# A change to a kernel

A Trainium2 kernel in Tile. Each change is traced through the code before it is run; then its result is given, and at the end why.

## The inputs

From the reference program:

~~~python
D_MODEL = 2048
BATCH = 1
SEQ = 512
DEPTH = 1
POOL_WIDTH = D_MODEL // 2
POOL_WINDOWS = (2, 4, 8, 16)
POOL_GROUPS = len(POOL_WINDOWS)
POOL_GROUP_DIM = POOL_WIDTH // POOL_GROUPS
SB_HEAD_DIM = 128
SB_HEADS = (D_MODEL // 2) // SB_HEAD_DIM
SB_WIDTH = SB_HEADS * SB_HEAD_DIM
N_BRANCHES = 2
IN_WIDTH = POOL_WIDTH + 3 * SB_WIDTH + N_BRANCHES * D_MODEL
D_FF = 4 * D_MODEL
Q_BLOCK = 128
N_MOD = 6
EPS = 1e-6
kernel_name = "hybrid_pool_stickbreak_gated_block"
_drawn_inputs = setup_inputs
def setup_inputs(seed: int = 0) -> dict:
    key = jax.random.key(seed)
    ks = jax.random.split(key, 20)
    f32 = jnp.float32
    L = DEPTH
    def nrm(k, shape, fan_in, gain=1.0):
        return jax.random.normal(k, shape, f32) * (gain * fan_in ** -0.5)
    return {
        "x": jax.random.normal(ks[0], (BATCH, SEQ, D_MODEL), f32),
        "c": jax.random.normal(ks[1], (BATCH, D_MODEL), f32),
        "w_ada": nrm(ks[2], (L, D_MODEL, N_MOD * D_MODEL), D_MODEL, 0.5),
        "b_ada": 0.02 * jax.random.normal(ks[3], (L, N_MOD * D_MODEL), f32),
        "norm1_w": 1.0 + 0.05 * jax.random.normal(ks[4], (L, D_MODEL), f32),
        "w_in": nrm(ks[5], (L, D_MODEL, IN_WIDTH), D_MODEL),
        "q_norm_w": 1.0 + 0.05 * jax.random.normal(ks[6], (L, SB_HEAD_DIM), f32),
        "k_norm_w": 1.0 + 0.05 * jax.random.normal(ks[7], (L, SB_HEAD_DIM), f32),
        "w_pool": nrm(ks[8], (L, POOL_GROUPS, POOL_GROUP_DIM, POOL_GROUP_DIM), POOL_GROUP_DIM),
        "pool_scale": 1.0 + 0.1 * jax.random.normal(ks[9], (L, POOL_WIDTH), f32),
        "w_a_up": nrm(ks[10], (L, POOL_WIDTH, D_MODEL), POOL_WIDTH),
        "w_b_up": nrm(ks[11], (L, SB_WIDTH, D_MODEL), SB_WIDTH),
        "w_o": nrm(ks[12], (L, D_MODEL, D_MODEL), D_MODEL),
        "norm2_w": 1.0 + 0.05 * jax.random.normal(ks[13], (L, D_MODEL), f32),
        "w_ff1": nrm(ks[14], (L, D_MODEL, D_FF), D_MODEL),
        "w_ff2": nrm(ks[15], (L, D_FF, D_MODEL), D_FF),
    }
def setup_inputs(seed=0):
    import zlib
    import numpy as np
    out = dict(_drawn_inputs(seed))
    spreads = {}
    factors = {'norm1_w': 5.35, 'q_norm_w': 8.0, 'k_norm_w': 8.0, 'pool_scale': 3.803, 'norm2_w': 8.0}
    for name, (base, spread) in spreads.items():
        noise = np.random.default_rng([zlib.crc32(name.encode()), seed]).standard_normal(out[name].shape)
        drawn = base * np.exp(spread * noise) if base else spread * noise
        out[name] = __import__('jax').numpy.asarray(drawn.astype(out[name].dtype))
    for name, factor in factors.items():
        out[name] = (out[name] * factor).astype(out[name].dtype)
    return out
~~~

## The kernel

This version passes the check below. Parts that the changes do not touch are left out, as marked.

~~~python
import math
from collections import deque
from contextlib import ExitStack
import concourse.bass as bass
import concourse.tile as tile
from concourse import mybir
from concourse.masks import make_identity
from concourse._compat import with_exitstack
F32 = mybir.dt.float32
F32R = mybir.dt.float32r
AF = mybir.ActivationFunctionType
ALU = mybir.AluOpType
PSUM = bass.MemoryType.PSUM
P = 128
T = 512
D = 2048
KT = D // P
NT = T // P
NH = 8
HD = 128
EPS = 1e-6
WINDOWS = (2, 4, 8, 16)
Q0, K0, V0, GA0, GB0 = 1024, 2048, 3072, 4096, 6144
SLOTS = 65
RAW = 4
RX, SMALL = 8, 12
SPLIT = 5
AHEAD = 4
TAIL = 4
BLOCKS = (1, 1, 2, 2, 2, 2, 2, 2, 2)
EARLY = (0, 1, 1) + (0,) * 6
ON_PE = ((16, 16),) * 3 + ((12, 12),) + ((8, 12),) * 5
PLACES = (None,) + ((4, 6, 7, 2),) * 2 + ((4, 7, 10, 0),) * 6
STAGGER = 9
KEYS = 3
SECOND_V = 1
LATE = (9, 10), (11,), (12, 13, 14, 15)
def f(ap):
    return ap.bitcast(F32)
class Item:
    def __init__(self, go, load=None, prep=None, takes=None, frees=None, ticks=0, makes=None, uses=None):
        self.go, self.load, self.prep, self.takes, self.frees, self.ticks = go, load, prep, takes, frees, ticks
        one = int(go is not None and prep is not None)
        self.makes, self.uses = one if makes is None else makes, one if uses is None else uses
def loads_first(items, n):
    out = []
    for it in items:
        if it.load and len(out) < n:
            out.append(Item(None, it.load, takes=it.takes))
            it.load = it.takes = None
    return out
def spread(main, side, upto=1.0):
    out, n = [], max(1, int(len(main) * upto))
    done = 0
    for i, m in enumerate(main):
        out.append(m)
        want = min(len(side), -(-len(side) * (i + 1) // n))
        out += side[done:want]
        done = want
    return out + side[done:]
def pin_order(tc):
    last = {}
    for ins in list(tc.nc.cur_bb.bb.instructions):
        if type(ins).__name__.startswith("Bass"):
            continue
        if ins.engine in last:
            tc.add_manual_dep(ins, last[ins.engine].name,
                              mybir.DependencyInfo(mybir.DependencyClass.NoSync, mybir.DependencyReason.DATA),
                              reason="program order")
        last[ins.engine] = ins
@with_exitstack
def block_kernel(ctx: ExitStack, tc: tile.TileContext, x, c, w_ada, b_ada, norm1_w, w_in, q_norm_w,
# ... lines 73 to 77 left out
    const = ctx.enter_context(tc.tile_pool(name="const", bufs=1))
    dram = ctx.enter_context(tc.tile_pool(name="dram", bufs=1, space=bass.MemoryType.DRAM))
    front = ctx.enter_context(ExitStack())
    fconst = front.enter_context(tc.tile_pool(name="fconst", bufs=1))
    wp = front.enter_context(tc.tile_pool(name="wp", bufs=RAW))
    sl = front.enter_context(tc.tile_pool(name="sl", bufs=SLOTS))
    acc = front.enter_context(tc.tile_pool(name="acc", bufs=4, space=PSUM))
    misc = front.enter_context(tc.tile_pool(name="misc", bufs=1, space=PSUM))
    count = [0]
    def name_of(name):
        count[0] += 1
        return f"{name}_{count[0]}"
    def slot(dtype=F32, name="t"):
        return sl.tile([P, T], dtype, tag="slot", name=name_of(name))
    turn = [0]
    def accum():
        turn[0] += 1
        more = phase["banks"]
        if turn[0] % (4 + more) < 4:
            return acc.tile([P, T], F32, tag="acc", name=name_of("ps"))
        return ps_pool().tile([P, T], F32, tag=phase["tag"], name=name_of("ps"))
    def misc_ps():
        return misc.tile([P, T], F32, tag="misc", name=name_of("pm"))
    def split_into(src, hi, lo, scale=None):
        if scale is None:
            nc.scalar.activation(hi, src, AF.Copy)
            nc.vector.tensor_tensor(lo, src, f(hi), op=ALU.subtract)
        else:
            nc.scalar.activation(hi, src, AF.Copy, scale=scale)
            nc.vector.scalar_tensor_tensor(lo, src, scale, f(hi), op0=ALU.mult, op1=ALU.subtract)
    def split(src, name="s", scale=None):
        hi, lo = slot(F32R, name + "h"), slot(F32R, name + "l")
        split_into(src, hi, lo, scale)
        return hi, lo
    def newton(v, r, t):
        nc.vector.tensor_tensor(t, v, r, op=ALU.mult)
        nc.vector.scalar_tensor_tensor(t, t, -0.5, r, op0=ALU.mult, op1=ALU.mult)
        nc.vector.scalar_tensor_tensor(r, t, 1.5, r, op0=ALU.add, op1=ALU.mult)
    def rsqrt_table(v, r):
        nc.scalar.activation(r, v, AF.Ln)
        nc.scalar.activation(r, r, AF.Exp, scale=-0.5)
    ident = const.tile([P, P], F32, name="ident")
    make_identity(nc, ident)
    ones = fconst.tile([P, P], F32, name="ones")
    nc.gpsimd.memset(ones, 1.0)
    ones_r = fconst.tile([P, P], F32R, name="ones_r")
    nc.vector.tensor_copy(ones_r, ones)
    tri_f = fconst.tile([P, P], F32, name="tri_f")
    nc.gpsimd.affine_select(out=tri_f, in_=ones, pattern=[[-1, P]], compare_op=ALU.is_gt, fill=0.0,
                            base=0, channel_multiplier=1)
    tri = fconst.tile([P, P], F32R, name="tri")
    nc.vector.tensor_copy(tri, tri_f)
    low = fconst.tile([P, P], F32R, name="low")
    nc.vector.tensor_tensor(low, ones, tri_f, op=ALU.subtract)
    rcount = fconst.tile([P, 16], F32, name="rcount")
# ... lines 133 to 135 left out
    def open_pools(sb=None, ps=None, banks=0, tag="more"):
        phase["banks"], phase["tag"], turn[0] = banks, tag, 0
        for kind, args in (("sb", sb), ("ps", ps)):
            if phase[kind] is not None:
                phase[kind][0].close()
                phase[kind] = None
            if args is not None:
                name, bufs = args
                stack = ExitStack()
                kw = {} if kind == "sb" else {"space": PSUM}
                phase[kind] = (stack, stack.enter_context(tc.tile_pool(name=name, bufs=bufs, **kw)))
    def sb_pool():
        return phase["sb"][1]
    def ps_pool():
        return phase["ps"][1]
    open_pools(("rx", RX), ("st", 3), 1, "st")
    def start_ps():
        return ps_pool().tile([P, T], F32, tag="st", name=name_of("st"))
# ... lines 154 to 167 left out
    vaT = fconst.tile([P, P], F32, name="vaT")
    cT = fconst.tile([P, 16], F32, name="cT")
    vbT = fconst.tile([P, 10], F32, name="vbT")
    baT, n1T, n2T = vaT[:, 0:96], vaT[:, 96:112], vaT[:, 112:128]
    psT = vbT[:, 2:10]
    sc = fconst.tile([P, KT], F32, name="sc")
    scz = fconst.tile([P, KT, 32], F32, name="scz")
    nc.gpsimd.memset(scz, 0.0)
    wqk = fconst.tile([P, 1], F32, name="wqk")
    def log_exp():
        nc.scalar.preload_act_table_set("natural_log_exp_and_others")
    def condition():
        pv = misc_ps()
        nc.tensor.transpose(pv[:, 0:16], vc[0:16, :], ident[0:16, 0:16])
        nc.vector.tensor_copy(cT, pv[:, 0:16])
        nc.scalar.activation(sc, cT, AF.Sigmoid)
        log_exp()
        nc.vector.tensor_tensor(sc, sc, cT, op=ALU.mult)
        nc.vector.tensor_copy(scz[:, :, 0:1], sc.rearrange("p (k o) -> p k o", o=1))
    def vectors():
        pv = misc_ps()
        nc.tensor.transpose(pv[:, 0:P], va, ident)
        nc.vector.tensor_copy(vaT, pv[:, 0:P])
        pv = misc_ps()
        nc.tensor.transpose(pv[:, 0:10], vb[0:10, :], ident[0:10, 0:10])
        nc.vector.tensor_copy(vbT, pv[:, 0:10])
        nc.vector.scalar_tensor_tensor(wqk, vbT[:, 0:1], 1.0 / math.sqrt(HD), vbT[:, 1:2],
                                       op0=ALU.mult, op1=ALU.mult)
    a1, sh1, a2, sh2 = (const.tile([P, KT], F32, name=n) for n in ("a1", "sh1", "a2", "sh2"))
    def rms_rows(ssq, name):
        rv, rr, rt = (const.tile([P, NT], F32, name=name + n) for n in "vrt")
# ... lines 199 to 209 left out
        yield pr
        rb = slot(name="rb")
        nc.vector.tensor_copy(rb, pr)
        yield rb
    raw_free = {"sl": 0, "wp": RAW, "rx": 0}
    def room(cell):
        for pool in ("sl", "wp", "rx") if cell["small"] else ("wp", "rx"):
            if raw_free[pool] > 0:
                return pool
    def load_raw(cell, w, k0, nk, c0, width):
        cell["pool"] = room(cell) or "wp"
        raw_free[cell["pool"]] -= 1
        if cell["pool"] == "sl":
            raw = cell["raw"] = slot(name="raw")
        else:
            pool = wp if cell["pool"] == "wp" else sb_pool()
            raw = cell["raw"] = pool.tile([P, 2 * T], F32, tag="raw", name=name_of("raw"))
# ... lines 227 to 232 left out
    def split_tiles():
        return (wp.tile([P, T], F32R, tag="whi", name=name_of("whi"), bufs=SPLIT),
                wp.tile([P, T], F32R, tag="wlo", name=name_of("wlo"), bufs=SPLIT))
    def products(ps, lh, ll, rh, rl, start, stop, **kw):
        nc.tensor.matmul(ps, lhsT=lh, rhs=rh, start=start, stop=False, **kw)
        nc.tensor.matmul(ps, lhsT=lh, rhs=rl, start=False, stop=False, **kw)
        nc.tensor.matmul(ps, lhsT=ll, rhs=rh, start=False, stop=stop, **kw)
    def group(w, c0, act, evac, k_lo, k_hi, w_k0=0, token_major=False, ticks=1, tail=1):
        cells = {}
        ps, items = [None] * 4, []
        for k0 in range(k_lo, k_hi, 2):
            nk = min(2, k_hi - k0)
            cell = {"small": nk == 1}
            def load(k0=k0, nk=nk, cell=cell):
                load_raw(cell, w, w_k0 + k0, nk, c0, T)
            for kk in range(nk):
                def prep(kk=kk, cell=cell):
                    cell[kk] = split_tiles()
                    split_into(cell["raw"][:, kk * T:(kk + 1) * T], *cell[kk])
                def go(k=k0 + kk, kk=kk, cell=cell):
                    cells[k] = cell[kk]
                    if k_hi - tail <= k < k_hi - 1:
                        return
                    last = k == k_hi - 1
                    for i in range(4):
                        if ps[i] is None:
                            ps[i] = accum()
                        cols = slice(i * P, (i + 1) * P)
                        for q in range(k_hi - tail, k_hi) if last else (k,):
                            (wh, wl), (ah, al) = cells[q], act[q]
                            if token_major:
                                products(ps[i], ah[:, cols], al[:, cols], wh, wl, q == k_lo, q == k_hi - 1)
                            else:
                                products(ps[i], wh[:, cols], wl[:, cols], ah, al, q == k_lo, q == k_hi - 1)
                        if last:
                            evac(i, ps[i])
                uses = tail if k0 + kk == k_hi - 1 else 1 if k0 + kk < k_hi - tail else 0
                items.append(Item(go, load if kk == 0 else None, prep, cell if kk == 0 else None,
                                  cell if kk == nk - 1 else None, ticks, uses=uses))
        return items
    def block_group(w, c0, act, evac, k0, nk, token_major):
        cell = {"small": nk == 1}
        def load():
            load_raw(cell, w, k0, nk, c0, T)
        def prep():
            for kk in range(nk):
                cell[kk] = split_tiles()
                split_into(cell["raw"][:, kk * T:(kk + 1) * T], *cell[kk])
        def go(i):
            ps, cols = accum(), slice(i * P, (i + 1) * P)
            for kk in range(nk):
                (wh, wl), (ah, al) = cell[kk], act[k0 + kk]
                if token_major:
                    products(ps, ah[:, cols], al[:, cols], wh, wl, kk == 0, kk == nk - 1)
                else:
                    products(ps, wh[:, cols], wl[:, cols], ah, al, kk == 0, kk == nk - 1)
            evac(i, ps)
        return ([Item(lambda: go(0), load, prep, cell, cell, makes=nk, uses=0)]
                + [Item(lambda i=i: go(i)) for i in (1, 2)] + [Item(lambda: go(3), uses=nk)])
    def do(fn, *args):
        return Item(lambda: fn(*args))
    def ada(section, k0, nk, finish, on_pe=0, extra=None):
        width = nk * P
        col0 = section * D + k0 * P
        per = (T if on_pe else 2 * T) // width
        st, items = {}, []
        for c0 in range(0, KT, per):
            cell = {"small": on_pe > 0}
            def load(c0=c0, cell=cell):
                load_raw(cell, w_ada, c0, per, col0, width)
            def go(c0=c0, cell=cell):
                if c0 == 0 and on_pe:
                    st["ps"] = start_ps()
                for k in range(c0, c0 + per):
                    raw = cell["raw"][:, (k - c0) * width:(k - c0 + 1) * width]
                    if k < on_pe:
                        j = k % 4
                        nc.tensor.matmul(st["ps"][32 * j:32 * (j + 1), 0:width], lhsT=scz[:, k, :], rhs=raw,
                                         start=k < 4, stop=k >= on_pe - 4, tile_position=(0, 32 * j),
                                         skip_group_check=True)
                        continue
                    if k == on_pe:
                        st["sum"] = slot(name="ada")
                    s = st["sum"][:, 0:width]
                    if k == 0:
                        nc.vector.tensor_scalar(s, raw, sc[:, 0:1], None, op0=ALU.mult)
                    else:
                        before = st["ps"][:, 0:width] if k == on_pe else s
                        nc.vector.scalar_tensor_tensor(s, raw, sc[:, k:k + 1], before, op0=ALU.mult, op1=ALU.add)
            if on_pe:
                items.append(Item(go, load, takes=cell, frees=cell))
            else:
                items.append(Item(None, load, go, takes=cell, frees=cell))
        if on_pe:
            def copy():
                if on_pe == KT:
                    st["sum"] = slot(name="ada")
                    nc.scalar.activation(st["sum"][:, 0:width], st["ps"][:, 0:width], AF.Copy)
            return items, [Item(copy)] + [Item(lambda fn=fn: fn(st)) for fn in finish]
        return items + [Item(None, extra if n == 0 else None, lambda fn=fn: fn(st))
                        for n, fn in enumerate(finish)]
    def ada_columns(section, k0, nk, dest, norm=None, on_pe=0):
        def finish(st):
            s, pr = st["sum"], misc_ps()
            for j in range(nk):
                nc.tensor.matmul(pr[:, j:j + 1], lhsT=s[:, j * P:(j + 1) * P], rhs=ones[:, 0:1],
                                 start=True, stop=True)
            bias = baT[:, section * KT + k0:section * KT + k0 + nk]
            o = dest[:, k0:k0 + nk]
            if norm is None:
                nc.vector.tensor_tensor(o, pr[:, 0:nk], bias, op=ALU.add)
            else:
                nc.vector.scalar_tensor_tensor(o, pr[:, 0:nk], 1.0, bias, op0=ALU.add, op1=ALU.add)
                nc.vector.tensor_tensor(o, o, norm[:, k0:k0 + nk], op=ALU.mult)
        return ada(section, k0, nk, ([] if on_pe else [lambda st: None]) + [finish], on_pe)
    def ada_rows(section, kb, dest):
        col0, cell = section * D + kb * T, {}
        def load():
            cell["b"] = slot(name="brow")
            nc.sync.dma_start(cell["b"][0:1, :], b_ada[col0:col0 + T].rearrange("(o n) -> o n", o=1))
        def parts(st):
            s = st["sum"]
            nc.vector.tensor_tensor(s[0:1, :], s[0:1, :], cell["b"][0:1, :], op=ALU.add)
            st["hi"], st["lo"] = split(s, "adr")
        def sums(st):
            pr = st["pr"] = misc_ps()
            nc.tensor.matmul(pr, lhsT=ones_r, rhs=st["hi"], start=True, stop=False)
            nc.tensor.matmul(pr, lhsT=ones_r, rhs=st["lo"], start=False, stop=True)
            dest[kb] = slot(name="gate")
            nc.scalar.activation(dest[kb], pr, AF.Copy)
        return ada(section, 4 * kb, 4, [parts, lambda st: None, lambda st: None, sums], extra=load)
    rowd = dram.tile([3, 4, T], F32, name="rowd")
    turned = const.tile([P, 2, KT], F32, name="turned")
    def ada_turned(section, kb):
        n, col0, cell = section - 3, section * D + kb * T, {}
        def load():
            cell["b"] = slot(name="brow")
            nc.sync.dma_start(cell["b"][0:1, :], b_ada[col0:col0 + T].rearrange("(o n) -> o n", o=1))
        def parts(st):
            s = st["sum"]
            if n == 2:
                nc.vector.tensor_tensor(s[0:1, :], s[0:1, :], cell["b"][0:1, :], op=ALU.add)
            st["hi"], st["lo"] = split(s, "adr")
        def sums(st):
            pr = misc_ps()
            nc.tensor.matmul(pr, lhsT=ones_r, rhs=st["hi"], start=True, stop=False)
            nc.tensor.matmul(pr, lhsT=ones_r, rhs=st["lo"], start=False, stop=True)
            nc.scalar.activation(st["sum"][0:1, :], pr[0:1, :], AF.Copy)
            nc.gpsimd.dma_start(rowd[n, kb:kb + 1, :], st["sum"][0:1, :])
            if n < 2:
                with nc.allow_non_contiguous_dma("a row onto partitions"):
                    nc.gpsimd.dma_start(turned[:, n, 4 * kb:4 * kb + 4], rowd[n, kb].rearrange("(a p) -> p a", p=P))
        return ada(section, 4 * kb, 4, [parts, lambda st: None, lambda st: None, sums],
                   extra=load if n == 2 else None)
    def second_columns():
        nc.vector.tensor_tensor(sh2, turned[:, 0, :], baT[:, 3 * KT:4 * KT], op=ALU.add)
        nc.vector.scalar_tensor_tensor(a2, turned[:, 1, :], 1.0, baT[:, 4 * KT:5 * KT], op0=ALU.add, op1=ALU.add)
        nc.vector.tensor_tensor(a2, a2, n2T, op=ALU.mult)
    side, waiting = [], deque()
    clock = {"now": 0, "next": 0}
    def tick():
        clock["now"] += 1
        if waiting and clock["now"] >= clock["next"] and waiting[0][0]():
            _, makers, gap = waiting.popleft()
            side.extend(m() for m in makers)
            clock["next"] = clock["now"] + gap
        for g in list(side):
            try:
                next(g)
            except StopIteration:
                side.remove(g)
    def drain():
        while side or waiting:
            tick()
    def each(fn, args):
        def steps():
            for a in args:
                fn(a)
                yield
        return steps()
    h = [None] * KT
    xT = [slot(name="xT") for _ in range(KT)]
    ssq = const.tile([P, NT, 4], F32, name="ssq")
    condition()
    norm = rms_rows(ssq, "n1")
    for half in range(2):
        ts = (2 * half, 2 * half + 1)
        cols = slice(half * 256, half * 256 + 256)
        for t in ts:
            for j in range(4):
                nc.scalar.activation(slot(name="junk"), xs[t][j], AF.Square, accum_out=ssq[:, t, j:j + 1])
        for k in range(0, KT, 2):
            if half and 4 <= k <= 8:
                next(norm)
# ... lines 427 to 438 left out
    def make_h(k):
        hh, hl = slot(F32R, "hh"), slot(F32R, "hl")
        nc.vector.scalar_tensor_tensor(xT[k], xT[k], a1[:, k:k + 1], rb[1], op0=ALU.mult, op1=ALU.mult)
        nc.scalar.activation(hh, xT[k], AF.Identity, bias=sh1[:, k:k + 1])
        yield
        nc.vector.scalar_tensor_tensor(hl, xT[k], sh1[:, k:k + 1], f(hh), op0=ALU.add, op1=ALU.subtract)
        h[k] = (hh, hl)
        yield
# ... lines 447 to 449 left out
    def add_up(tiles, b):
        def evac(i, ps):
            if b == 0:
                tiles[i] = slot(name="sum")
                nc.scalar.activation(tiles[i], ps, AF.Copy)
            else:
                nc.vector.tensor_tensor(tiles[i], ps, tiles[i], op=ALU.add)
        return evac
    raw_free.update(rx=RX, sl=SMALL)
    stream = []
    starts = [sum(BLOCKS[:b]) for b in range(len(BLOCKS))]
    def ada_block(b, main):
        k0, nk = starts[b], BLOCKS[b]
        g1, (copy1, end1) = ada_columns(1, k0, nk, a1, n1T, on_pe=ON_PE[b][0])
        g0, (copy0, end0) = ada_columns(0, k0, nk, sh1, on_pe=ON_PE[b][1])
        steps = [make_h(k) for k in range(k0, k0 + nk)]
        hs = [do(next, g) for _ in range(2) for g in steps]
        n1, e1, e0, early = PLACES[b] if main else (0, 0, 0, 0)
        return (loads_first(main, 4 if EARLY[b] else 0) + spread(main[:n1], g1) + [copy1] + spread(main[n1:e1], g0)
                + [end1, copy0] + main[e1:e0] + [end0] + hs[:early] + spread(main[e0:], hs[early:], 0.6))
    def row_sums():
        rb[1] = list(norm)[-1]
    stream += ada_block(0, [])
    stream[5:5] = [do(row_sums)]
    lead = len(stream)
    for b, (k0, nk) in enumerate(zip(starts, BLOCKS)):
# ... lines 476 to 479 left out
    OFF = (0, 512, 1024, 896)
# ... lines 481 to 485 left out
    def put(store, key):
        store[key] = [None] * 4
        def evac(i, ps):
            store[key][i] = slot(name="pr")
            nc.scalar.activation(store[key][i], ps, AF.Copy)
        return evac
    def split_v(g):
        vs[g] = [None] * NT
        def one(i):
            vs[g][i] = split(vraw[g][i], "v")
        return each(one, range(NT))
    def keys(p):
        st = kq[p] = {"k": [None, None]}
        kv, rk, kt = (const.tile([P, 8], F32, name=f"{n}{p}") for n in ("kv", "rk", "kt"))
        for i in range(2):
            sq = slot(name="ksq")
            nc.scalar.activation(sq, qk[p][2 + i], AF.Square)
            yield
            pk = misc_ps()
            for s in range(NT):
                nc.tensor.matmul(pk[:, s:s + 1], lhsT=sq[:, s * P:(s + 1) * P], rhs=ones[:, 0:1],
                                 start=True, stop=True)
            st["k"][i] = split(qk[p][2 + i], "k")
            yield
            nc.vector.tensor_scalar(kv[:, 4 * i:4 * i + 4], pk[:, 0:4], 1.0 / HD, EPS, op0=ALU.mult, op1=ALU.add)
        rsqrt_table(kv, rk)
        newton(kv, rk, kt)
        st["rk"] = rk
        yield
    def wide(dtype=F32, name="w"):
        return sb_pool().tile([P, W5], dtype, tag="at", name=name_of(name))
    def zps(name):
        return ps_pool().tile([P, 1536], F32, tag="z", name=name_of(name))
    def before_query(t):
        for s in range(NT):
            d = t[:, OFF[s]:OFF[s] + P]
            nc.gpsimd.affine_select(out=d, in_=d, pattern=[[1, P]], compare_op=ALU.is_gt, fill=0.0,
                                    base=0, channel_multiplier=-1)
    def head(p, i):
        hd = 2 * p + i
        g, hc = hd // 4, (hd % 4) * P
        span = [slice(OFF[s], OFF[s] + T - s * P) for s in range(NT)]
        q = qk[p][i]
        sq = slot(name="sq")
        nc.scalar.activation(sq, q, AF.Square)
        yield
        sqh, sql = split(sq, "sq")
        yield
        pq = misc_ps()
        nc.tensor.matmul(pq, lhsT=ones_r, rhs=sqh, start=True, stop=False)
        nc.tensor.matmul(pq, lhsT=ones_r, rhs=sql, start=False, stop=True)
        yield
        v, r = slot(name="qv"), slot(name="qr")
        nc.vector.tensor_scalar(v, pq, 1.0 / HD, EPS, op0=ALU.mult, op1=ALU.add)
        rsqrt_table(v, r)
        yield
        newton(v, r, sq)
        nc.vector.scalar_tensor_tensor(r, q, wqk, r, op0=ALU.mult, op1=ALU.mult)
        yield
        qh, ql = split(r, "qn")
        yield
        kh, kl = kq[p]["k"][i]
        z = zps("z")
        for s in range(NT):
            ks, ts = slice(s * P, (s + 1) * P), slice(s * P, T)
            products(z[:, span[s]], kh[:, ks], kl[:, ks], qh[:, ts], ql[:, ts], True, True)
        yield
# ... lines 553 to 572 left out
        nh, nlo = wide(F32R, "nh"), wide(F32R, "nlo")
        split_into(nl, nh, nlo)
        yield
        suf = zps("suf")
# ... lines 577 to 588 left out
        ah, al = wide(F32R, "ah"), wide(F32R, "al")
        split_into(zs, ah, al)
        yield
        po = misc_ps()
# ... lines 593 to 596 left out
        yield
        attn[hd] = slot(name="attn")
        nc.scalar.activation(attn[hd], po, AF.Copy)
        yield
# ... lines 601 to 617 left out
    def pool_steps(g2):
        for i in range(4):
            u, w = us[g2][i], WINDOWS[2 * g2 + i // 2]
            cur, step = u, 1
            while step < w:
                nxt = slot(name="us")
                nc.vector.tensor_copy(nxt[:, 0:step], cur[:, 0:step])
                nc.vector.tensor_tensor(nxt[:, step:], cur[:, step:], cur[:, 0:T - step], op=ALU.add)
                cur, step = nxt, 2 * step
                if step in (4, 16):
                    yield
            pd = slot(name="pd")
            nc.vector.tensor_tensor(pd[:, 0:w - 1], cur[:, 0:w - 1], rcount[:, 0:w - 1], op=ALU.mult)
            nc.vector.tensor_tensor(pd[:, 0:w - 1], pd[:, 0:w - 1], u[:, 0:w - 1], op=ALU.subtract)
            nc.vector.scalar_tensor_tensor(pd[:, w - 1:], cur[:, w - 1:], 1.0 / w, u[:, w - 1:],
                                           op0=ALU.mult, op1=ALU.subtract)
            pieces[4 * g2 + i] = split(pd, "pd")
            yield
    def mix(g):
        cell = {"small": True}
        def load():
            load_raw(cell, w_pool[g], 0, 2, 0, 256)
        def prep():
            cell["w"] = split_tiles()
            split_into(cell["raw"][:, 0:T], *cell["w"])
        def go():
            wh, wl = cell["w"]
            for e in range(2):
                pm = accum()
                for ci in range(2):
                    cols = slice(ci * 256 + e * P, ci * 256 + (e + 1) * P)
                    products(pm, wh[:, cols], wl[:, cols], *pieces[2 * g + ci], ci == 0, ci == 1)
                yp[2 * g + e] = split(pm, "yp", psT[:, 2 * g + e:2 * g + e + 1])
        return [Item(go, load, prep, cell, cell)]
    sig = {}
    def put_sig(kind, j):
        def evac(i, ps):
            s = sig[kind, 4 * j + i] = slot(name="sig")
            nc.scalar.activation(s, ps, AF.Sigmoid)
        return evac
    def win(cols, evac):
        return group(w_in, cols, h, evac, 0, KT)
    stream += win((Q0 + 512, K0 + 512), put(qk, 2))
    stream += win((Q0 + 768, K0 + 768), put(qk, 3))
# ... lines 662 to 664 left out
    ga1 = win(GA0 + T, put_sig("a", 1))
    ga1[5:5] = [do(lambda: side.append(pool_steps(0)))]
    stream += ga1
    stream.append(do(drain))
    merged, ms = [None] * KT, [None] * KT
    gate1, gate2 = [None] * 4, [None] * 4
    stream.append(do(lambda: open_pools(("mg", 1), ("pb", 3), 3)))
    def merged_tile(n):
        return sb_pool().tile([P, T], F32, name=f"merged_{n}")
    def put_ya(j):
        def evac(i, ps):
            n = 4 * j + i
            s = sig.pop(("a", n))
            if merged[n] is None:
                merged[n] = merged_tile(n)
            nc.vector.tensor_tensor(merged[n], ps, s, op=ALU.mult)
        return evac
    def put_ga(j):
        def evac(i, ps):
            n = 4 * j + i
            merged[n] = sig["a", n] = merged_tile(n)
            nc.scalar.activation(merged[n], ps, AF.Sigmoid)
        return evac
    def put_yb(j):
        def evac(i, ps):
            n = 4 * j + i
            s = sig.pop(("b", n))
            nc.vector.tensor_tensor(s, ps, s, op=ALU.mult)
            nc.vector.tensor_tensor(merged[n], merged[n], s, op=ALU.add)
        return evac
    def split_attn(i):
        attn_s[i] = split(attn[i], "at")
    def split_merged(n):
        ms[n] = split(merged[n], "ms")
    stream += mix(0) + mix(1)
    stream.append(do(lambda: side.append(pool_steps(1))))
    stream += win(GA0 + 2 * T, put_ga(2))
    stream.append(do(drain))
    stream += mix(2) + mix(3)
    main = []
    main += win(GA0 + 3 * T, put_ga(3))
    for j in range(4):
        main += group(w_a_up, T * j, yp, put_ya(j), 0, 8)
    side_ada = []
    for kb in range(2):
        side_ada += ada_columns(4, 4 * kb, 4, a2, n2T)
        side_ada += ada_columns(3, 4 * kb, 4, sh2)
    stream += spread(main, side_ada)
    main = [do(lambda: side.append(each(split_attn, range(NH))))]
    for j in range(4):
        main += win(GB0 + T * j, put_sig("b", j))
        if j == 3:
            main.append(do(lambda: side.append(each(split_merged, range(12)))))
        main += group(w_b_up, T * j, attn_s, put_yb(j), 0, 8, ticks=2)
    side_ada = []
    for kb in range(4):
        side_ada += ada_rows(2, kb, gate1)
    for kb in range(2, 4):
        side_ada += ada_columns(4, 4 * kb, 4, a2, n2T)
        side_ada += ada_columns(3, 4 * kb, 4, sh2)
    stream += spread(main, side_ada, 0.9)
    stream.append(do(drain))
    stream += [do(split_merged, n) for n in range(12, 16)]
    x2 = [[None] * 4 for _ in range(NT)]
    x2d = dram.tile([T, D], F32, name="x2d")
    xt, xts = [None] * 4, ExitStack()
    ssq2 = const.tile([P, NT, 4], F32, name="ssq2")
    def open_xt():
        pool = xts.enter_context(tc.tile_pool(name="xt", bufs=1, side="right", reuse_waits="tile"))
        for s in range(4):
            xt[s] = pool.tile([P, 2, 4, 256], F32, name=f"xt{s}")
        rb[2] = pool.tile([P, T], F32, name="rbx")
    def load_x2(j):
        def load():
            for t in range(NT):
                x2[t][j] = slot(name="x2")
                nc.sync.dma_start(x2[t][j], x[t * P:(t + 1) * P, T * j:T * (j + 1)])
        return Item(lambda: None, load)
    def put_o(j):
        def evac(t, ps):
            if j == t == 3:
                for k in LATE[0]:
                    transpose_x2(k)
            tmp = slot(name="wo")
            nc.vector.tensor_tensor(tmp, ps, gate1[j], op=ALU.mult)
            nc.vector.tensor_tensor(x2[t][j], x2[t][j], tmp, op=ALU.add)
            nc.scalar.activation(tmp, x2[t][j], AF.Square, accum_out=ssq2[:, t, j:j + 1])
            nc.gpsimd.dma_start(x2d[t * P:(t + 1) * P, T * j:T * (j + 1)], x2[t][j])
            if j == t == 3:
                second_norm()
        return evac
    def order(k):
        return (0, 1, 2, 3) if k % 2 else (2, 3, 0, 1)
    def transpose_x2(k, dve=False):
        pt = ps_pool().tile([P, T], F32, tag="pt", name=name_of("pt"))
        for o, t in enumerate(order(k)):
            nc.tensor.transpose(pt[:, o * P:(o + 1) * P], x2[t][k // 4][:, k % 4 * P:(k % 4 + 1) * P], ident)
        o = xt[k // 4][:, k // 2 % 2, k % 2 * 2:k % 2 * 2 + 2, :]
        if dve:
            nc.vector.tensor_scalar(o, pt.rearrange("p (b n) -> p b n", b=2), a2[:, k:k + 1], None, op0=ALU.mult)
        else:
            nc.scalar.activation(o, pt, AF.Copy, scale=a2[:, k:k + 1])
    def scale_x(b, by):
        for i, blocks in ((0, b[:, 1:3, :]), (1, b[:, 0:4:3, :])):
            nc.vector.tensor_tensor(blocks, blocks, by[:, i * 256:i * 256 + 256].rearrange(
                "p (o n) -> p o n", o=1).broadcast_to([P, 2, 256]), op=ALU.mult)
    def second_norm():
        rv, rr, rt = (const.tile([P, NT], F32, name="n2" + n) for n in "vrt")
        nc.vector.tensor_reduce(rv, ssq2, axis=mybir.AxisListType.X, op=ALU.add)
        nc.vector.tensor_scalar(rv, rv, 1.0 / D, EPS, op0=ALU.mult, op1=ALU.add)
        for k in LATE[1]:
            transpose_x2(k)
# ... lines 777 to 785 left out
        nc.vector.tensor_copy(rb[2], pr)
    stream += [do(log_exp), do(lambda: open_pools(None, ("pt", 3), 1, "pt")), do(open_xt)]
    main = []
    for j in range(4):
        items = [load_x2(j)] + group(w_o, T * j, ms, put_o(j), 0, KT, token_major=True, ticks=0,
                                       tail=TAIL if j == 3 else 1)
        if j:
            for n in range(4):
                if 4 * j - 4 + n not in LATE[0] + LATE[1] + LATE[2]:
                    items[4 + 2 * n:4 + 2 * n] = [do(transpose_x2, 4 * j - 4 + n)]
        main += items
    side_ada = []
    for kb in range(4):
        side_ada += ada_turned(5, kb)
    stream += spread(main, side_ada, 0.9)
    loaded = prepped = ahead = 0
    def load_next():
        nonlocal loaded
        s = stream[loaded]
        if s.load:
            s.load()
        loaded += 1
    def free(cell):
        if cell is not None:
            raw_free[cell["pool"]] += 1
    def prep_next():
        nonlocal prepped, ahead
        s = stream[prepped]
        if s.prep:
            s.prep()
            ahead += s.makes
            free(s.frees)
        prepped += 1
    def prep_weights(n):
        while n > 0:
            n -= stream[prepped].makes
            prep_next()
# ... lines 823 to 840 left out
    NP, GROUPS, CH, CP = 8, 32, 8, 4
    FIRST = 3
    HELD = (1, 2, 4, 7, 5, 6, 3)
    B11, B12, B21, B22 = range(4)
    PERIOD = ((1, 0), (7, 0), (3, 1), (6, 0), (2, 0), (5, 0), (4, 0))
    LOADS = {1: ("B11", B11), 7: ("T", B12), 3: ("B22", B22), 2: ("B21", B21)}
    CHAIN = {1: "X", 6: "X", 5: "X", 3: "X", 7: "Z", 4: "Z", 2: "Y"}
    RAWS, RING, EARLIER = 7, 3, 4
    ffl, ffr, ffb = (ctx.enter_context(ExitStack()) for _ in range(3))
    def pool(stack, name, bufs, side="left", **kw):
        return stack.enter_context(tc.tile_pool(name=name, bufs=bufs, side=side, reuse_waits="tile", **kw))
# ... lines 852 to 854 left out
    hd = dram.tile([GROUPS, P, 7, 256], F32, name="hd")
    have = {"raw": RAWS}
    def raw_tile():
        have["raw"] -= 1
        return rawp.tile([P, 2 * T], F32, tag="raw", name=name_of("raw"))
    def split_w(raw):
        hi, lo = (ring.tile([P, 2 * T], F32R, tag=t, name=name_of(t)) for t in ("fhi", "flo"))
        split_into(raw, hi, lo)
        return hi, lo
    S = {}
    def s_tile(i, c):
        S[i, c] = sp.tile([P, 2, CP, 256], F32R, tag=f"S{i}", name=name_of(f"S{i}"))
        return S[i, c]
    class Unit:
        def __init__(self, i, key, src, mm, after=None, before=None):
            self.i, self.key, self.src, self.mm, self.after, self.before = i, key, src, mm, after, before
    def sequence(n, make):
        return [u for t in range(n + 1) for i, behind in PERIOD if 0 <= t - behind < n for u in make(t - behind, i)]
    later = []
    def steps():
        for s in list(later):
            if next(s, s) is s:
                later.remove(s)
    BOTH = slice(0, 2)
    def tiles_of(i, s, a, e):
        return S[i, s // 2][:, a, s % 2 * 2 + e.start:s % 2 * 2 + e.stop, :]
    def scale(s, e=BOTH):
        for e in range(e.start, e.stop):
            scale_x(xt[s][:, e, :, :], rb[2])
    def shift(s, e=BOTH):
        for e in range(e.start, e.stop):
            for k in range(2):
                half = xt[s][:, e, 2 * k:2 * k + 2, :]
                nc.scalar.activation(half, half, AF.Identity, bias=sh2[:, 4 * s + 2 * e + k:4 * s + 2 * e + k + 1])
    def split_shifted(s, e):
        parts = [(tiles_of(i, s, 0, slice(e, e + 1)), tiles_of(i, s, 1, slice(e, e + 1)), xt[s][:, e:e + 1, b, :],
                  sh2[:, 4 * s + 2 * e + b // 2:4 * s + 2 * e + b // 2 + 1]) for i, b in AS_IS]
        for hi, _, v, by in parts:
            nc.scalar.activation(hi, v, AF.Identity, bias=by)
        for hi, lo, v, by in parts:
            nc.vector.scalar_tensor_tensor(lo, v, by, f(hi), op0=ALU.add, op1=ALU.subtract)
    def split_x(s, blocks, e=BOTH):
        for i, b in blocks:
            nc.scalar.activation(tiles_of(i, s, 0, e), xt[s][:, e, b, :], AF.Copy)
        for i, b in blocks:
            nc.vector.tensor_tensor(tiles_of(i, s, 1, e), xt[s][:, e, b, :], f(tiles_of(i, s, 0, e)),
                                    op=ALU.subtract)
    AS_IS = (1, 1), (2, 2), (3, 0), (4, 3)
    def sums_x(s):
        b = [xt[s][:, :, i, :] for i in range(4)]
        nc.vector.tensor_tensor(b[3], b[3], b[0], op=ALU.subtract)
        nc.vector.tensor_tensor(b[0], b[1], b[0], op=ALU.subtract)
        nc.vector.scalar_tensor_tensor(b[1], b[3], -1.0, b[1], op0=ALU.mult, op1=ALU.subtract)
        nc.vector.scalar_tensor_tensor(b[2], b[2], -1.0, b[1], op0=ALU.mult, op1=ALU.subtract)
    def first_units():
# ... lines 910 to 929 left out
        def part(wh, wl, at, g, m):
            jobs = []
            for row in range(2):
                if m == 0:
                    banks[g, row] = bank.tile([P, 2, 256], F32, tag="bank", name=name_of("C"))
# ... lines 935 to 949 left out
        def mm(m):
            def go(wh, wl):
                for g in range(2):
                    part(wh, wl, 4 * g, g, m)
            return go
        def mm2(m):
            def go(wh, wl):
                for e in range(2):
                    part(wh, wl, 4 * e, 2, m + e)
            return go
        def after():
            def relu(g, hr, wait):
                nc.scalar.activation(hr[:, 1:3, :], banks[g, 0], AF.Relu)
                nc.scalar.activation(hr[:, 0:4:3, :], banks[g, 1], AF.Relu)
                later.append(finish(g, hr, wait))
# ... lines 965 to 972 left out
        def src(gm):
            def load(raw, _):
                for i, (g, m) in enumerate(gm):
                    nc.sync.dma_start(raw[:, i * T:(i + 1) * T].rearrange("p (q n) -> p q n", n=P),
                                      w_ff1[g, :, :, m, :].rearrange("q p n -> p q n"))
            return load
# ... lines 979 to 986 left out
    def h_tile(g):
        return (pools["evac"] if g % 2 else hrp).tile([P, 8, 256], F32, tag="hr", bufs=1 + g % 2, name=name_of("hr"))
    def finish(g, hr, wait=0):
        for _ in range(wait):
            yield
        nc.scalar.activation(hr[:, 0:4, :], hr[:, 0:4, :], AF.Square)
        yield
        nc.vector.tensor_tensor(hr[:, 4:6, :], hr[:, 1:4:2, :], hr[:, 0:1, :].broadcast_to([P, 2, 256]),
                                op=ALU.subtract)
        nc.vector.scalar_tensor_tensor(hr[:, 6, :], hr[:, 5, :], -1.0, hr[:, 1, :], op0=ALU.mult, op1=ALU.subtract)
        nc.vector.scalar_tensor_tensor(hr[:, 7, :], hr[:, 2, :], -1.0, hr[:, 6, :], op0=ALU.mult, op1=ALU.subtract)
        yield
        (nc.gpsimd if g < FIRST or g == GROUPS - 1 else nc.scalar).dma_start(hd[g], hr[:, 1:8, :])
    def ff1_units(first):
        state = {}
        def make(t, i):
            g, st = first + t, state.setdefault(t, {})
            def mm(wh, wl):
                new = i in (1, 7, 2)
                if new:
                    st[CHAIN[i]] = bank.tile([P, T], F32, tag="bank", name=name_of("M"))
# ... lines 1008 to 1017 left out
            def copy(name):
                st[name] = pools["evac"].tile([P, T], F32, tag="cp", bufs=5, name=name_of(name))
                nc.scalar.activation(st[name], st[CHAIN[i]], AF.Copy)
            def whole():
                h, c4 = h_tile(g), st["c"].rearrange("p b (a n) -> p b a n", a=2)
                nc.vector.tensor_tensor(h[:, 0:4, :], c4[:, :, 0, :], c4[:, :, 1, :], op=ALU.add)
                yield
                nc.scalar.activation(h[:, 0:2, :], h[:, 0:2, :], AF.Relu)
                nc.scalar.activation(h[:, 2:4, :], h[:, 2:4, :], AF.Relu, scale=-1.0)
                yield from finish(g, h)
            def after():
# ... lines 1029 to 1033 left out
                else:
                    if i == 2:
                        st["c"] = pools["evac"].tile([P, 4, T], F32, tag="c", name=name_of("c"))
# ... lines 1037 to 1040 left out
            def src(raw, q):
                return w_ff1[g, q].rearrange("p m n -> p (m n)")
            return [Unit(i, (1, t, 0), src, mm, after)]
        return make
    def load_s(i, c):
        s = s_tile(i, c)
        nc.sync.dma_start(f(s[:, 1, :, :]), hd[CP * c:CP * c + CP, :, HELD.index(i), :].rearrange("m p n -> p m n"))
    def make_s(i, c):
        hi, lo = (S[i, c][:, a, :, :] for a in range(2))
        nc.scalar.activation(hi, f(lo), AF.Copy)
        nc.vector.tensor_tensor(lo, f(lo), f(hi), op=ALU.subtract)
    made = []
    def next_first():
        i = (1, 7, 6, 2, 5, 4, 3)[len(made)]
        make_s(i, 0)
        made.append(i)
    keep, acc2 = {}, {}
    def hold(k, i):
        tile_ = f(sp.tile([P, 2, CP, 256], F32R, tag=f"S{i}", name=name_of("hold")))
        tile_ = tile_.rearrange("p a m n -> p (a m n)")
        if k < 4:
            for half in range(2):
                v = keep[half, k] = tile_[:, half * 2 * T:(half + 1) * 2 * T].rearrange("p (t n) -> p t n", t=2)
                nc.sync.dma_start(v, x2d[half * 256:(half + 1) * 256, T * k:T * (k + 1)].rearrange(
                    "(t p) n -> p t n", p=P))
        else:
            for j in range(4):
                keep["g", j] = tile_[:, j * T:(j + 1) * T]
                nc.sync.dma_start(keep["g", j], rowd[2, j:j + 1, :].broadcast_to([P, T]))
    def gated(j):
        return keep["g", j].rearrange("p (o n) -> p o n", o=1).broadcast_to([P, 2, T])
    def put(half, j, a):
        nc.vector.tensor_tensor(a, a, gated(j), op=ALU.mult)
        nc.vector.tensor_tensor(a, keep[half, j], a, op=ALU.subtract if j % 2 else ALU.add)
        store(half, j, a)
    def store(half, j, a):
        nc.sync.dma_start(out[half * 256:(half + 1) * 256, T * j:T * (j + 1)].rearrange("(t p) n -> p t n", p=P), a)
    ff2_state = {}
    def ff2_units(gn, i):
        c, n = divmod(gn, 2)
        st = ff2_state.setdefault(gn, {})
# ... lines 1082 to 1084 left out
        def open_sums():
            while later:
                steps()
            ffr.close()
            accp = pool(ffr, "acc2", 1, "right")
            for m, b in ((1, "12"), (1, "21"), (1, "22"), (0, "12"), (1, "11"), (0, "21"), (0, "22"), (0, "11")):
                acc2[m, b] = accp.tile([P, 2, T], F32, name=f"acc_{m}{b}")
        def mm_of(half):
            def mm(wh, wl):
# ... lines 1094 to 1096 left out
                if half == 0:
                    if gn == 0 and len(made) < 7:
                        next_first()
                    if new:
                        st[CHAIN[i]] = pools["bank2"].tile([P, 2, T], F32, tag="bank", name=name_of("M"))
# ... lines 1102 to 1136 left out
        def src_of(half):
            return lambda raw, q: w_ff2[c, n, q, :, 2 * half:2 * half + 2, :].rearrange("p m n -> p (m n)")
        return [Unit(i, (2, gn, half), src_of(half), mm_of(half), after if half else None) for half in range(2)]
    units = first_units() + sequence(GROUPS - FIRST, ff1_units(FIRST)) + sequence(2 * CH, ff2_units)
    raw, ready = {}, {}
# ... lines 1142 to 1144 left out
    def load_ahead():
        while done["load"] < len(loads) and have["raw"] > 0:
            u = units[loads[done["load"]]]
            tile_ = raw_tile()
            if u.i == 0:
                u.src(tile_, None)
                raw[u.key, "P"] = tile_
            else:
                what, q = LOADS[u.i]
                raw[u.key, what] = tile_
                nc.sync.dma_start(tile_, u.src(None, q))
            done["load"] += 1
    def add_weights(u, what, q):
        nc.gpsimd.dma_start(raw[u.key, what], u.src(None, q), accum_op=ALU.add)
    def sum_ahead(upto):
        while done["sum"] < len(sums) and sums[done["sum"]] <= upto and (units[sums[done["sum"]]].key, "T") in raw:
            add_weights(units[sums[done["sum"]]], "T", B22)
            done["sum"] += 1
# ... lines 1163 to 1166 left out
        def take(what, last):
            ready[n] = split_w(raw[u.key, what])
            if last:
                drop(what)
        def drop(what):
            del raw[u.key, what]
            have["raw"] += 1
        def add(what):
            nc.vector.tensor_tensor(raw[u.key, "T"], raw[u.key, "T"], raw[u.key, what], op=ALU.add)
# ... lines 1176 to 1215 left out
_INS = ["x", "c", "w_ada", "b_ada", "norm1_w", "w_in", "q_norm_w", "k_norm_w", "w_pool", "pool_scale",
        "w_a_up", "w_b_up", "w_o", "norm2_w", "w_ff1", "w_ff2"]
_OUTS = [((1, T, D), "float32")]
def kernel(**inputs):
# ... lines 1220 to 1226 left out
    for name in _INS:
# ... lines 1228 to 1234 left out
        args.append(nc.dram_tensor(f"in_{name}_dram", a.shape, _mybir.dt.from_np(a.dtype), kind="ExternalInput").ap())
    for i, (shape, dtype) in enumerate(_OUTS):
        dt = _mybir.dt.from_np(_np.dtype(dtype))
        args.append(nc.dram_tensor(f"out_{i}_dram", shape, dt, kind="ExternalOutput").ap())
# ... lines 1239 to 1244 left out
~~~

## The check

Each version is built for the chip and then run in the instruction-level simulator with its race detector on. The run must end, and the outputs must be finite and agree with the reference within bounds. A version can fail by a data race, a semaphore race, a deadlock, NaN or inf, wrong values, a read of memory that it has not written, or a refusal by the build. The simulator fills memory that was never written with NaN and refuses most reads of bytes that still belong to an earlier tile. Tile gives a tile its slot at its first write; tiles of one tag take their slots in the order in which the code first writes them, while other ready work may be reordered; a deadlock over slots is found when the kernel is built. The race detector takes semaphore waits and drains, with what follows from them, as order. Queue order serves between TensorE's matmuls and transposes, except in the row-tile case below; on another engine it does not order a compute instruction's write after an earlier compute instruction's read, whatever the distance. It also counts as data races, when nothing orders them, two engines on one PSUM bank and 32-partition quadrant, reads included; two matmuls from different row tiles of one tiling mode into one bank and quadrant; and two Pool instructions in which different Q7 cores both read or both write the same 16 partitions, the cores being counted from each operand's start partition. A wait on an engine's compute instruction covers its earlier compute instructions. Most reads of SBUF or PSUM bytes last written under another tensor's name are refused, padding included.

## Change 1, to the kernel above

~~~diff
--- before.py
+++ after.py
@@ -372,7 +372,8 @@
             s = st["sum"]
             if n == 2:
                 nc.vector.tensor_tensor(s[0:1, :], s[0:1, :], cell["b"][0:1, :], op=ALU.add)
-            st["hi"], st["lo"] = split(s, "adr")
+            st["hi"], st["lo"] = slot(F32R, "adrh"), s.bitcast(F32R)
+            split_into(s, st["hi"], st["lo"])
         def sums(st):
             pr = misc_ps()
             nc.tensor.matmul(pr, lhsT=ones_r, rhs=st["hi"], start=True, stop=False)
@@ -707,8 +708,8 @@
         main += group(w_a_up, T * j, yp, put_ya(j), 0, 8)
     side_ada = []
     for kb in range(2):
-        side_ada += ada_columns(4, 4 * kb, 4, a2, n2T)
-        side_ada += ada_columns(3, 4 * kb, 4, sh2)
+        side_ada += ada_turned(4, kb)
+        side_ada += ada_turned(3, kb)
     stream += spread(main, side_ada)
     main = [do(lambda: side.append(each(split_attn, range(NH))))]
     for j in range(4):
@@ -720,11 +721,11 @@
     for kb in range(4):
         side_ada += ada_rows(2, kb, gate1)
     for kb in range(2, 4):
-        side_ada += ada_columns(4, 4 * kb, 4, a2, n2T)
-        side_ada += ada_columns(3, 4 * kb, 4, sh2)
+        side_ada += ada_turned(4, kb)
+        side_ada += ada_turned(3, kb)
     stream += spread(main, side_ada, 0.9)
     stream.append(do(drain))
-    stream += [do(split_merged, n) for n in range(12, 16)]
+    stream += [do(split_merged, n) for n in range(12, 16)] + [do(second_columns)]
     x2 = [[None] * 4 for _ in range(NT)]
     x2d = dram.tile([T, D], F32, name="x2d")
     xt, xts = [None] * 4, ExitStack()
~~~

### Trace

1. The diff, hunk by hunk.
 - `ada_turned.parts`: one new `slot(F32R, "adrh")` for the high part. The low part becomes `s.bitcast(F32R)`, the bytes of `st["sum"]`. `split_into` is unchanged.
 - Phase of `w_a_up`: four `ada_columns` calls (sections 4 and 3, kb 0 and 1) become `ada_turned`. This touches tag "slot", the `misc` bank, `rowd[0..1, kb]` and `turned[:, n, 4*kb:4*kb+4]`.
 - Phase of `w_b_up`: the same for kb 2 and 3.
 - `second_columns` is appended after the last `split_merged`. It writes `sh2` and `a2` from `turned`.

2. Is the in-place split legal? `nc.scalar.activation(hi, src, AF.Copy)` reads `s`, then `nc.vector.tensor_tensor(lo, src, f(hi), op=ALU.subtract)` reads `s` and writes the same bytes element for element. Input and output have one shape and step, and a two-tensor operation has no 2-port mode that would run halves apart. The vector write needs `hi`, so it follows the ScalarE read. `make_s` already writes `lo` over `f(lo)`, which it reads in the same way. The arithmetic closes.

3. Is the later overwrite of row 0 ordered? `nc.scalar.activation(st["sum"][0:1, :], pr[0:1, :], AF.Copy)` reads `pr`, which the matmul over `st["lo"]` finishes. The write therefore follows the matmul's read of those bytes. The DMA to `rowd` reads row 0 afterwards through a tracked tile. Closed.

4. Indices. Section 4 gives n = 1 and section 3 gives n = 0, inside `rowd` [3, 4, T] and `turned` [P, 2, KT]. For kb = 3 the columns are 12:16. The weight columns start at `section * D + k0 * P`: section 4, kb 1 gives 8192 + 512, as `ada_columns(4, 4, 4)` did. For n < 2 `extra` is None, and `cell["b"]` is read only for n == 2. `rearrange("(a p) -> p a", p=P)` puts column 128a + p at [p, a], the layout `ada_columns` produced by `s[:, j * P:(j + 1) * P]`.

5. `second_columns`: `sh2` is `turned[:, 0, :]` plus `baT` 48:64. `a2` is `(turned[:, 1, :] + 1 + baT[64:80]) * n2T`. Both match the removed formula. All eight row passes precede it in the stream, and `a2` is first read by `transpose_x2`, which is added later. Values close.

6. Slots are next, because a pass now holds more than before. `ada_columns` held one slot, `st["sum"] = slot(name="ada")`, and its finish used it directly. `ada_turned` holds the sum and the high part together until the two matmuls in `sums`. The pool has `SLOTS = 65`. Which tiles of tag "slot" are live when the first new high part is written?

7. Where is that write? `main` there is `win(GA0 + 3 * T, ...)`, 16 items, then four `w_a_up` groups of 8: 48 items. Each new pass has `range(0, 16, 2)` = 8 load items plus 4 finishers = 12, so `side_ada` has 48. `spread` with `upto` 1.0 places one side item after each main item. The first `parts` is side item 8, following main item 8, in the middle of the gate product. It runs as a prep, so it may be issued a few items earlier, never later.

8. The live tiles, each with the line that reads it later.
 - `h`: 16 pairs (`slot(F32R, "hh"), slot(F32R, "hl")`) = 32. `win(GB0 + T * j, ...)` still needs all of them.
 - `yp`: 8 pairs from `split(pm, "yp", ...)` = 16. `mix(0)` to `mix(3)` come earlier in the stream, and `group(w_a_up, T * j, yp, ...)` reads them from main item 16.
 - `attn`: `attn[hd] = slot(name="attn")`, 8, with `stream.append(do(drain))` before. `split_attn` reads them only in the next phase.
 - `sig["a", 0..7]`: 8. `put_ya` pops a sig for every n. `put_ga` supplies only n = 8..15 in merged tiles. Those of n = 0..3 are made in lines left out, but the `mg` pool opens after the `ga1` product and `put_ya` allots `merged[n]` when it is None, so they are slots from `put_sig`, as `win(GA0 + T, put_sig("a", 1))` shows for 4..7.
 - the sum itself: 1.
 The total is 32 + 16 + 8 + 8 + 1 = 65. Before the change this filled the pool exactly. The high part is number 66.

9. Could one of the 65 be released without passing the new write? The first to go is `sig["a", 0]`, read by `put_ya(0)` at the end of the first `w_a_up` group, about main item 23. The sum is released only after `sums`, which needs the high part. `h`, `yp` and `attn` end later still.

10. Could that release run ahead of the blocked copy? `put_ya(0)` needs `w_a_up` products, whose weights need `nc.scalar.activation(hi, src, AF.Copy)` on ScalarE, issued after the blocked ScalarE copy. `pin_order` makes every instruction depend on the previous one of its engine ("program order"), so ScalarE cannot pass the blocked copy. TensorE is likewise held at the matmul of `sums`, which reads `st["hi"]` and stands ahead of the first `w_a_up` evacuation. The call of `pin_order` is in lines left out; the function has no other purpose. The cycle is: high part waits for a slot, the slot waits for `put_ya(0)`, that waits for ScalarE and TensorE work behind the high part.

11. Does a hidden early copy of `yp` or the sum lessen the count? If prep runs `AHEAD = 4` products early, the high part comes around main item 4, still after `mix(3)` in the stream, so the count stands. Sharing bytes for the low part saved the 67th slot, not the 66th.

12. The second phase: sig a is gone by then and `ada_rows` already holds sum, brow, hi and lo there. The new passes hold two slots each, and each comes after the `ada_rows` passes. The total cannot be formed exactly, and the earlier phase is met first.

13. Weighing: indices, order and formulas hold. The slot demand of 66 against 65 arises in the `w_a_up` phase, before any new result is used. Expected is a deadlock over slots, found at the build. The remaining doubt is the unseen call of `pin_order`, without which the scheduler might run later work first, or an unseen early release.

Verdict before the run: it deadlocks (chance of passing: 10 in 100).

### Result

The version deadlocked.

~~~text
DeadlockException: Deadlock detected!
Tile adrh_1262_5876 (needed by I-5877, InstActivation from kernel.py::103) is waiting for a slot of tag 'slot' of pool 'sl' (bufs=65); all of that tag's slots are held by ada_1217_5683, attn_1003_4577, attn_1044_4826, attn_1087_5058, attn_748_3190, attn_805_3489, attn_851_3755, attn_904_4033, attn_950_4299, hh_111_475, hh_156_614, hh_219_817, hh_221_821, hh_275_1058, hh_277_1062, hh_338_1317, hh_340_1321, hh_404_1583, hh_406_1587, hh_466_1840, hh_468_1844, hh_523_2086, hh_525_2090, hh_574_2325, hh_576_2329, hl_112_476, hl_157_615, hl_220_818, hl_222_822, hl_276_1059, hl_278_1063, hl_339_1318,  [cut]
Tile raw_1265_5883 (needed by I-5884, InstDMACopy from kernel.py::232) is waiting for a slot of tag 'raw' of pool 'wp' (bufs=4); all of that tag's slots are held by raw_1254_5820, raw_1257_5840, raw_1258_5842, raw_1261_5862.
If the tiles on a line above must be live at the same time, raise bufs= for their tag or give some of them another tag.
  line 1240, in kernel: with _tile.TileContext(nc) as tc:
~~~

## Trying a fix

Steps 8 to 10 found this: `adrh_1262_5876` is tile 66 for `bufs=65`, with `ada_1217_5683` the sum; the holder list is cut. The `raw_1265_5883` line is likely fallout. Sections 3 and 4 need a column sum that takes no high part.

~~~diff
--- before.py
+++ after.py
@@ -373,10 +373,13 @@
             if n == 2:
                 nc.vector.tensor_tensor(s[0:1, :], s[0:1, :], cell["b"][0:1, :], op=ALU.add)
-            st["hi"], st["lo"] = slot(F32R, "adrh"), s.bitcast(F32R)
-            split_into(s, st["hi"], st["lo"])
+                st["hi"], st["lo"] = slot(F32R, "adrh"), s.bitcast(F32R)
+                split_into(s, st["hi"], st["lo"])
         def sums(st):
             pr = misc_ps()
-            nc.tensor.matmul(pr, lhsT=ones_r, rhs=st["hi"], start=True, stop=False)
-            nc.tensor.matmul(pr, lhsT=ones_r, rhs=st["lo"], start=False, stop=True)
+            if n < 2:
+                nc.tensor.matmul(pr, lhsT=ones, rhs=st["sum"], start=True, stop=True)
+            else:
+                nc.tensor.matmul(pr, lhsT=ones_r, rhs=st["hi"], start=True, stop=False)
+                nc.tensor.matmul(pr, lhsT=ones_r, rhs=st["lo"], start=False, stop=True)
             nc.scalar.activation(st["sum"][0:1, :], pr[0:1, :], AF.Copy)
             nc.gpsimd.dma_start(rowd[n, kb:kb + 1, :], st["sum"][0:1, :])
~~~

Sections 3 and 4 now hold only the sum, as `ada_columns` did, so the count returns to 65. The fp32 matmul of `ones` with the sum fills one bank of 512 columns and gives the same column sums. Section 5 keeps the in-place split. The open risks are the two DMAs through `rowd` and the denser spread of 96 side items in the `w_b_up` phase, where fewer slots should be live. A pass is likely. Chance of passing: 82 in 100.

The patched version was refused by the build.

~~~text
DOES NOT COMPILE: [INTERNAL_ERROR] [NCC_INLA001] Unhandled exception with message: === BIR verification failed ===
Reason: Instruction output is consumed by FP32r matmult I-9195 but is not rounded to FP32r
Instruction: I-8840
Opcode: TensorScalarPtr
Instruction Source: (TensorScalarPtr: I-8840)Source Kernel "kernel:"File "kernel.py",line 318
Output index: 0
Argument AP:
Access Pattern: [[512,128],[1,512]]
Offset: 0
Memory Location: {ada_1831_8839}@SB<0,187360>(128x2048)#Internal DebugInfo: <ada_1831_8839||[128, 512]>
[cut]
~~~

### A second try, on top of the first

The first try's cause held: the deadlock is gone, and a fault that it hid now shows. The message names `ada_1831_8839` and line 318. I-8840 is a TensorScalarPtr with fp32 output, which fits `nc.vector.tensor_scalar(s, raw, sc[:, 0:1], None, op0=ALU.mult)`, the first write of a sum. I-9195 is an FP32r matmul over those bytes. Only section 5 still makes one, through change 1's `s.bitcast(F32R)` as `st["lo"]`. The later subtraction does write F32R there, but the verifier still counts the plain fp32 write as a source. `make_s` differs: its tile is F32R and a DMA fills it. The repair has to keep fp32-written bytes out of an FP32r matmul. Summing all three sections in fp32 does so, and keeps the slot saving that a separate low part would give up.

~~~diff
--- before.py
+++ after.py
@@ -373,13 +373,7 @@
             if n == 2:
                 nc.vector.tensor_tensor(s[0:1, :], s[0:1, :], cell["b"][0:1, :], op=ALU.add)
-                st["hi"], st["lo"] = slot(F32R, "adrh"), s.bitcast(F32R)
-                split_into(s, st["hi"], st["lo"])
         def sums(st):
             pr = misc_ps()
-            if n < 2:
-                nc.tensor.matmul(pr, lhsT=ones, rhs=st["sum"], start=True, stop=True)
-            else:
-                nc.tensor.matmul(pr, lhsT=ones_r, rhs=st["hi"], start=True, stop=False)
-                nc.tensor.matmul(pr, lhsT=ones_r, rhs=st["lo"], start=False, stop=True)
+            nc.tensor.matmul(pr, lhsT=ones, rhs=st["sum"], start=True, stop=True)
             nc.scalar.activation(st["sum"][0:1, :], pr[0:1, :], AF.Copy)
             nc.gpsimd.dma_start(rowd[n, kb:kb + 1, :], st["sum"][0:1, :])
~~~

No FP32r matmul reads an `ada` tile any more: `ones` and the sum are both fp32, as in `ada_columns`. Section 5 still adds its bias to row 0 before the matmul, and the copy back into row 0 waits for it. Each pass holds fewer slots than before, so no new deadlock should arise. What remains is a build rule or a race in the turned passes that the refusal hid, which seems unlikely. Chance of passing: 88 in 100.

The patched version passed the check.

The run confirms that with the sums in fp32 no deadlock or refusal is left. The patched version was not run on a chip. It cures both faults and gives up the change's high part and in-place split, but keeps the turned passes. `Each pass holds fewer slots than before` is false for sections 3 and 4: they hold one sum, as after the first try. `ada_rows` keeps its legal split and needs no mending.

## Why change 1 failed

The deciding rule is the message's: a tile waits while all its tag's slots are held. Before the change `ada_columns` protected these lines: it added only the sum and read it with an fp32 matmul.

The runs show a second fault, which the deadlock hid. By the verifier's message, an instruction whose output an FP32r matmul consumes has to round it to FP32r. `s.bitcast(F32R)` changes how the bytes are read, not how the fp32 accumulation wrote them. The subtraction that writes F32R over them afterwards did not satisfy the verifier. Before the change `split(s, "adr")` put both parts in F32R tiles of their own, so no FP32r matmul read an fp32 sum. In the patched version the sum is fp32 for its writers and its matmul alike, and there is no high part.

On a chip. The build stops while the instructions are being ordered, so no program exists and nothing reaches a chip.

The trace in hindsight. The forecast of a deadlock was right, and step 8 decided it. Step 7's 48 items on each side recount, as does the release near main item 23 in step 9. Step 2 is where the trace fell short: it found the in-place split legal from the order and shape of the accesses and from `make_s`, and did not ask which instructions write the sum as plain fp32. The first try showed that the build refuses it. Step 8's `sig` 0..3 were inferred from left-out lines, step 10 rested on an unseen call of `pin_order`, and step 11 on the unseen look-ahead loop. The result settles step 13's doubt about later work running first or an early release: neither freed a slot. The patched version passes with the turned passes in both phases, which bears out steps 4 and 5 on indices and values.

To carry over. When a pass is swapped for one that holds an extra tile of a shared tag, add up that tag's live tiles at each place where the pass is spread, and check whether the next release lies behind the blocked write. Sharing bytes for one part does not help if the other part is already one slot too many. And before an FP32r matmul reads a tile through a bitcast, check every instruction that writes that tile, not only the last.
